# A change to a kernel

A Trainium2 kernel in raw Bass. Each change is traced through the code before it is run; then its result is given, and at the end why.

## The inputs

From the reference program:

~~~python
D_MODEL = 1024
BATCH = 1
SEQ = 1024
DEPTH = 1
DEC_BATCH = 8
DEC_SEQ = 8
PAST_LEN = 2048
PAGE_SIZE = 128
ATTN_HEADS = 8
HEAD_DIM = 64
ATTN_WIDTH = ATTN_HEADS * HEAD_DIM
N_KV_HEADS = 2
KV_GROUP = ATTN_HEADS // N_KV_HEADS
IDX_HEADS = 8
IDX_DIM = 64
INDEX_TOPK = 256
ROPE_THETA = 500000.0
Q_BLOCK = 128
CONV_CH = D_MODEL - ATTN_WIDTH
CONV_WIDTH = 31
D_FF = 4 * D_MODEL
RMS_EPS = 1e-6
LN_EPS = 1e-5
IN_SIZES = (ATTN_WIDTH, N_KV_HEADS * HEAD_DIM, N_KV_HEADS * HEAD_DIM,
            IDX_HEADS * IDX_DIM, IDX_DIM, IDX_HEADS, CONV_CH, CONV_CH)
D_IN = sum(IN_SIZES)
kernel_name = 'hymba_conformer_dsa_decoder_step'
_drawn_inputs = setup_inputs
def setup_inputs(seed: int = 0) -> dict:
    key = jax.random.key(seed)
    ks = jax.random.split(key, 24)
    n_pages = PAST_LEN // PAGE_SIZE
    n_used = DEC_BATCH * n_pages
    n_pool = n_used + n_used // 4
    nrm = jax.random.normal
    f32 = jnp.float32
    page_table = jax.random.permutation(ks[0], n_pool)[:n_used].reshape(DEC_BATCH, n_pages).astype(jnp.int32)
    return {
        'x_prompt': nrm(ks[1], (BATCH, SEQ, D_MODEL), f32),
        'x_sample': nrm(ks[2], (DEC_BATCH, DEC_SEQ, D_MODEL), f32),
        'cache_k': nrm(ks[3], (DEPTH, n_pool, PAGE_SIZE, N_KV_HEADS, HEAD_DIM), f32),
        'cache_v': nrm(ks[4], (DEPTH, n_pool, PAGE_SIZE, N_KV_HEADS, HEAD_DIM), f32),
        'cache_idx_k': nrm(ks[5], (DEPTH, n_pool, PAGE_SIZE, IDX_DIM), f32),
        'state_conv': 0.5 * nrm(ks[6], (DEPTH, DEC_BATCH, CONV_WIDTH - 1, CONV_CH), f32),
        'page_table': page_table,
        'norm_mix_pre': 1.0 + 0.05 * nrm(ks[7], (DEPTH, D_MODEL), f32),
        'w_in': nrm(ks[8], (DEPTH, D_MODEL, D_IN), f32) * D_MODEL ** -0.5,
        'conv_dw_w': nrm(ks[9], (DEPTH, CONV_WIDTH, CONV_CH), f32) * CONV_WIDTH ** -0.5,
        'conv_dw_b': 0.02 * nrm(ks[10], (DEPTH, CONV_CH), f32),
        'conv_ln_g': 1.0 + 0.05 * nrm(ks[11], (DEPTH, CONV_CH), f32),
        'conv_ln_b': 0.02 * nrm(ks[12], (DEPTH, CONV_CH), f32),
        'w_out': nrm(ks[13], (DEPTH, ATTN_WIDTH + CONV_CH, D_MODEL), f32) * (ATTN_WIDTH + CONV_CH) ** -0.5,
        'norm_mix_post': 1.0 + 0.05 * nrm(ks[14], (DEPTH, D_MODEL), f32),
        'norm_mlp_pre': 1.0 + 0.05 * nrm(ks[15], (DEPTH, D_MODEL), f32),
        'w_up': nrm(ks[16], (DEPTH, D_MODEL, D_FF), f32) * D_MODEL ** -0.5,
        'w_down': nrm(ks[17], (DEPTH, D_FF, D_MODEL), f32) * D_FF ** -0.5,
        'norm_mlp_post': 1.0 + 0.05 * nrm(ks[18], (DEPTH, D_MODEL), f32),
    }
def setup_inputs(seed=0):
    import zlib
    import numpy as np
    out = dict(_drawn_inputs(seed))
    spreads = {}
    factors = {'conv_ln_b': 3.777}
    for name, (base, spread) in spreads.items():
        noise = np.random.default_rng([zlib.crc32(name.encode()), seed]).standard_normal(out[name].shape)
        drawn = base * np.exp(spread * noise) if base else spread * noise
        out[name] = __import__('jax').numpy.asarray(drawn.astype(out[name].dtype))
    for name, factor in factors.items():
        out[name] = (out[name] * factor).astype(out[name].dtype)
    return out
~~~

## The kernel

This version passes the check below. Parts that the changes do not touch are left out, as marked.

~~~python
from contextlib import ExitStack
import numpy as np
import concourse.bass as bass
from concourse import mybir
F32 = mybir.dt.float32
BF16 = mybir.dt.bfloat16
U32 = mybir.dt.uint32
I32 = mybir.dt.int32
ALU = mybir.AluOpType
ACT = mybir.ActivationFunctionType
AX_X = mybir.AxisListType.X
P = 128
D = 1024
KC = D // P
SEQ = 1024
NB = 8
NT = 8
T = SEQ + NB * NT
RT = SEQ // P + 1
PAST = 2048
PAGE = 128
NPG = PAST // PAGE
RUN = PAST // P
KEYS = PAST + NT
HD = 64
NH = 8
NKV = 2
GRP = NH // NKV
TOPK = 256
CCH = 512
CC = CCH // P
CW = 31
# ... lines 33 to 37 left out
LN_EPS = 1e-5
# ... lines 39 to 46 left out
TCH = ((0, 384), (384, 384), (768, T - 768))
def rows_of(i):
    return P if i < RT - 1 else NB * NT
def key_chunks(n):
    return [(s, min(512, n - s)) for s in range(0, n, 512)]
SEL_BLOCKS = [i for i in range(SEQ // P) if P * (i + 1) > TOPK]
SC_OFF = {}
_o = 0
for _i in SEL_BLOCKS:
    SC_OFF[_i] = _o
    _o += P * (_i + 1)
SC_COLS = _o
# ... lines 59 to 67 stand in the diff
        ps = whole.enter_context(nc.psum_tensor("ps", [P, 8, 512], F32))
        bank = [ps[:, i, :] for i in range(8)]
        def sb_in(stack, name, shape, dt=F32):
            return stack.enter_context(nc.sbuf_tensor(name, shape, dt))
        def sem(name):
            return whole.enter_context(nc.semaphore(name))
        m = {}
        m["identf"] = sb_in(whole, "identf", [P, P])
        m["identb"] = sb_in(whole, "identb", [P, P], BF16)
# ... lines 77 to 81 left out
        with ExitStack() as qkv:
# ... lines 83 to 93 left out
            with ExitStack() as st:
# ... lines 95 to 97 left out
                with ExitStack() as s2:
                    phase_project(nc, s2, sem, sb_in, ps, bank, m, a, out)
                with ExitStack() as s2:
                    phase_select(nc, s2, sem, sb_in, ps, bank, m, a, out)
            with ExitStack() as st:
                phase_attend(nc, st, sem, sb_in, ps, bank, m, a, out)
        with ExitStack() as st:
            phase_out_mlp(nc, st, sem, sb_in, ps, bank, m, a, out)
def phase_project(nc, st, sem, sb_in, ps, bank, m, a, out):
    identf, hT, wring, gvec, neghalf = m["identf"], m["hT"], m["wring"], m["gvec"], m["neghalf"]
    NPAIR = NB // 2
# ... lines 109 to 145 left out
    s_z = sem("p_z")
# ... lines 147 to 156 left out
    s_kt = sem("p_kt")
    s_ke = sem("p_ke")
# ... lines 159 to 163 left out
    s_se = sem("p_se")
# ... lines 165 to 186 left out
    with nc.Block() as block:
# ... lines 188 to 285 left out
            def normalise(i):
                n = rows_of(i)
                act.wait_ge(s_rs, i + 1)
                nc.scalar.activation(x[0:n, i % 2, :], x[0:n, i % 2, :], ACT.Copy,
                                     scale=rstd[0:n, i:i + 1]).then_inc(s_xn, 1)
# ... lines 291 to 303 left out
            def take_pages(e):
                act.wait_ge(s_kt, e + 1)
                pr, q = e // (NPG // 4), e % (NPG // 4)
                nc.scalar.copy(kiS[:, pr, q * 512:(q + 1) * 512], bank[2 + e % 2]).then_inc(s_ke, 1)
# ... lines 308 to 372 left out
                last = nc.tensor.matmul(bank[W_EVENT % 2][:, pr * NH:(pr + 1) * NH], m["rep"][:, pr, :],
                                        wi[0:NB * NT, RT - 1, :], start=True, stop=True)
            last.then_inc(s_tr, 1)
            def turn_pages(e):
                pr, q = e // (NPG // 4), e % (NPG // 4)
                pe.wait_ge(s_br, pr + 1)
                if e >= 2:
                    pe.wait_ge(s_ke, e - 1)
                for j in range(4):
                    last = nc.tensor.transpose(bank[2 + e % 2][:, j * P:(j + 1) * P], braid[:, 4 * q + j, :, :],
                                               identf[:])
                last.then_inc(s_kt, 1)
# ... lines 385 to 414 left out
        def _(dve):
# ... lines 416 to 434 left out
                    last = nc.vector.tensor_copy(m["kT"][:, cols], src[:, 1, :])
# ... lines 436 to 449 left out
            for b2 in range(2):
                for h2 in range(2):
                    src = qiT[h2 * HD:(h2 + 1) * HD, :, SEQ:T].rearrange("p c (r b t) -> p r c b t", b=2, t=NT)
                    dst = bqi[b2 * HD:(b2 + 1) * HD, :, b2, :, :].rearrange("p r (c h) t -> p r c h t", h=2)
                    last = nc.vector.tensor_copy(dst[:, :, :, h2, :], src[:, :, :, b2, :])
                src = kiT[b2 * HD:(b2 + 1) * HD, SEQ:T].rearrange("p (r b t) -> p r b t", b=2, t=NT)
# ... lines 456 to 477 left out
            for c, (s, n) in enumerate(key_chunks(KEYS)):
                dve.wait_ge(s_sw, NPAIR * (c + 1))
                if s < PAST:
                    nc.vector.tensor_copy(scoresS[:, s:s + n], bank[c % 2][0:NB * NT, 0:n]).then_inc(s_se, 1)
                else:
                    nc.vector.tensor_tensor(scoresS[:, s:s + n], bank[c % 2][0:NB * NT, 0:n], limS[:],
                                            ALU.min).then_inc(s_se, 1)
def phase_select(nc, st, sem, sb_in, ps, bank, m, a, out):
    identf, hT, wring, gvec = m["identf"], m["hT"], m["wring"], m["gvec"]
    moT, mask, maskS, scoresS = m["moT"], m["mask"], m["maskS"], m["scoresS"]
# ... lines 488 to 492 left out
    gate = sb_in(st, "gate", [P, 2, 384])
# ... lines 494 to 517 left out
    s_c = sem("s_c")
# ... lines 519 to 528 left out
    s_t = sem("s_t")
# ... lines 530 to 533 left out
    s_z = sem("s_z")
# ... lines 535 to 539 left out
    s_um = sem("s_um")
    s_un = sem("s_un")
    CONSTS = 6
# ... lines 543 to 554 stand in the diff
        def _(sp):
            wr = a["w_rows"].rearrange("(k p) n -> p k n", p=P)
            wu = a["w_u"].rearrange("(k p) n -> p k n", p=P)
            for name, dst in (("bits", bits), ("allones", allones), ("start", start), ("goal", goal),
                              ("causal", causal), ("cs", cs)):
                sp.dma_start(dst[:], a[name]).then_inc(s_c, 16)
# ... lines 561 to 569 left out
            for b in range(NB):
                sp.dma_start(out["conv_s"][b, HIST - NT:HIST, :], tail[b * NT:(b + 1) * NT, 1, :]).then_inc(s_ho, 16)
            sp.wait_ge(s_ho, 16 * (2 + NB))
# ... lines 573 to 578 stand in the diff
                zz = z[0:n, i % 3, :].rearrange("p (h d) -> p h d", d=HD)
                x1, x2 = zz[:, :, 0:HALF], zz[:, :, HALF:ROT]
                cos = cs[0:n, 0, i, :].unsqueeze(1).broadcast_to([n, NH, HALF])
                sin = cs[0:n, 1, i, :].unsqueeze(1).broadcast_to([n, NH, HALF])
# ... lines 583 to 586 left out
                nc.gpsimd.tensor_tensor(t[0], x1, cos, ALU.mult).then_inc(s_ro, 1)
                nc.gpsimd.tensor_tensor(t[1], x2, sin, ALU.mult).then_inc(s_ro, 1)
                nc.gpsimd.tensor_tensor(t[2], x2, cos, ALU.mult).then_inc(s_ro, 1)
                nc.gpsimd.tensor_tensor(t[3], x1, sin, ALU.mult).then_inc(s_ro, 1)
# ... lines 591 to 593 left out
                nc.gpsimd.tensor_tensor(x2, t[2], t[3], ALU.add).then_inc(s_rot, 1)
            for q, (n, c) in enumerate(uunits):
                t0, w = TCH[n]
# ... lines 597 to 609 left out
        def _(act):
# ... lines 611 to 616 left out
            def take_q(i):
                n = rows_of(i)
                act.wait_ge(s_z, i + 1)
                if i >= 3:
                    act.wait_ge(s_tq, i - 2)
                nc.scalar.copy(z[0:n, i % 3, :], bank[2 + i % 6][0:n, 0:QC]).then_inc(s_ze, 1)
            def take_u(q):
                n, c = uunits[q]
                t0, w = TCH[n]
                wp = min(w, SEQ - t0)
                b0 = 2 + 2 * (q % 3)
# ... lines 628 to 635 left out
            for it in range(BITS):
                act.wait_ge(s_cand, it + 1)
                for j in ACT_SETS:
                    n, sc, mk = sets[j]
                    last = nc.scalar.activation(mk, sc, ACT.Sign, bias=cand[0:n, j:j + 1].bitcast(F32),
                                                accum_out=count[0:n, j:j + 1])
# ... lines 642 to 705 left out
        def _(dve):
# ... lines 707 to 718 left out
            def count_all(which, against, op):
                for j in which:
                    n, sc, mk = sets[j]
                    last = nc.vector.tensor_scalar(mk, sc, against[0:n, j:j + 1].bitcast(F32), None, op, ALU.add,
                                                   accum_out=count[0:n, j:j + 1])
# ... lines 724 to 740 left out
                    nc.vector.tensor_scalar(m["qT"][:, :, i * P:i * P + n],
                                            bank[i % 2].rearrange("p (c t) -> p c t", c=4)[:, :, 0:n], SCALE, None,
                                            ALU.mult).then_inc(s_tqe, 1)
# ... lines 744 to 779 left out
            nc.vector.tensor_scalar(need[:], count[:], -1.0, float(TOPK), ALU.mult, ALU.add).then_inc(s_t, 1)
            dve.wait_ge(s_t, 1)
            for j, (n, sc, mk) in enumerate(sets):
# ... lines 783 to 790 left out
                last.then_inc(s_t, 1)
                dve.wait_ge(s_t, 5 * j + 2)
                nc.vector.tensor_tensor_scan(order[0:n, 0:w], tie[0:n, 0:w], tie[0:n, 0:w], 0.0, ALU.add,
                                             ALU.max).then_inc(s_t, 1)
                dve.wait_ge(s_t, 5 * j + 3)
                nc.vector.scalar_tensor_tensor(out=tie[0:n, 0:w], in0=order[0:n, 0:w], scalar=need[0:n, j:j + 1],
                                               in1=tie[0:n, 0:w], op0=ALU.is_le, op1=ALU.mult).then_inc(s_t, 1)
                dve.wait_ge(s_t, 5 * j + 4)
                for s, dst, _ in parts:
                    last = nc.vector.tensor_tensor(dst, dst, shaped(tie, s), ALU.add)
                last.then_inc(s_t, 1)
                dve.wait_ge(s_t, 5 * j + 5)
                nc.vector.tensor_scalar(mk, mk, BIG, -BIG, ALU.mult, ALU.add).then_inc(s_t, 1)
                dve.wait_ge(s_t, 5 * j + 6)
def phase_attend(nc, st, sem, sb_in, ps, bank, m, a, out):
    gvec, neghalf, u, us = m["gvec"], m["neghalf"], m["u"], m["us"]
    conv = m["moT"][:, CC:KC, :]
    identf, identb, moT, mask, maskS = m["identf"], m["identb"], m["moT"], m["mask"], m["maskS"]
    qT, kT, v, repb = m["qT"], m["kT"], m["v"], m["repb"]
    NPAIR = NB // 2
    NBLK = SEQ // P
# ... lines 812 to 816 left out
    kpage = sb_in(st, "kpage", [P, 2, RUN * P])
    vpage = sb_in(st, "vpage", [P, 2, 2, RUN * P])
    kpT = sb_in(st, "kpT", [P, 2, PAST])
    vnew = sb_in(st, "vnew", [NT, NB, P])
    bq = sb_in(st, "bq", [P, NB, NKV, GRP, NT])
    probS = sb_in(st, "probS", [P, KEYS])
    probST = sb_in(st, "probST", [P, NPG + 1, P])
    sm = sb_in(st, "sm", [P, 3, NPAIR])
# ... lines 825 to 847 stand in the diff
    s_at = sem("a_at")
    s_am = sem("a_am")
    s_kt = sem("a_kt")
    s_ke = sem("a_ke")
    s_ss = sem("a_ss")
    s_sm = sem("a_sm")
    s_sp = sem("a_sp")
    s_st = sem("a_st")
    s_se = sem("a_se")
    s_so = sem("a_so")
    s_sn = sem("a_sn")
    s_sa = sem("a_sa")
    s_sx = sem("a_sx")
    s_sf = sem("a_sf")
    s_cv = sem("a_cv")
    s_sum = sem("a_sum")
    s_cen = sem("a_cen")
    s_sq = sem("a_sq")
# ... lines 866 to 871 stand in the diff
    heads = [(i, g, kv) for i in range(NBLK) for g in range(GRP) for kv in range(NKV)]
# ... lines 873 to 879 stand in the diff
            sp.dma_start(dw[:], a["dw"]).then_inc(s_c, 16)
            sp.dma_start(ones[:], a["ones"]).then_inc(s_c, 16)
            for b in range(NB):
                sp.dma_start(vnew[:, b, :], v[b * NT:(b + 1) * NT, RT - 1, :]).then_inc(s_vn, 16)
        @block.gpsimd
        def _(pool):
            def load(cache, dst, b, s):
                pool.indirect_dma_start(out=dst, out_offset=None,
# ... lines 888 to 933 stand in the diff
                if j >= 3:
                    act.wait_ge(s_t, turns_before[j - 2])
                if j % NH == 0 and i >= 2:
                    act.wait_ge(s_ri, i - 1)
                nc.scalar.activation(prob[:, j % 3, 0:n],
                                     ps[:, 2 * (j % 2):2 * (j % 2) + 2, :].rearrange("p b n -> p (b n)")[:, 0:n],
                                     ACT.Exp, bias=mx[:, j % 4:j % 4 + 1],
# ... lines 941 to 962 stand in the diff
                    if q >= 2:
                        act.wait_ge(s_done, q - 1)
                    y = conv[:, c, t0:t0 + w]
# ... lines 966 to 1028 stand in the diff
                    pe.wait_ge(s_p, j - 1)
                for c, (s, n) in enumerate(key_chunks(P * (i + 1))):
                    o = bank[2 * (j % 2) + c][:, 0:n]
                    nc.tensor.matmul(o, identb[:], mask[:, MK_OFF[i] + s:MK_OFF[i] + s + n], start=True, stop=False)
                    last = nc.tensor.matmul(o, qT[kv * HD:(kv + 1) * HD, g, i * P:(i + 1) * P],
                                            kT[kv * HD:(kv + 1) * HD, s:s + n], start=False, stop=True)
                last.then_inc(s_s, 1)
            def turn(j):
                pe.wait_ge(s_p, j + 1)
# ... lines 1038 to 1053 stand in the diff
                for b in range(i + 1):
                    last = nc.tensor.matmul(bank[6 + i % 2][:, h * HD:(h + 1) * HD], probT[:, j % 2, b, :],
                                            v[:, b, kv * HD:(kv + 1) * HD], start=(b == 0), stop=(b == i))
                last.then_inc(s_o, 1)
            def turn_out(i):
                pe.wait_ge(s_ao, i + 1)
                for g in range(GRP):
                    last = nc.tensor.transpose(bank[6 + i % 2][:, g * P:(g + 1) * P],
                                               ao[:, i % 2, g, :, :].rearrange("p k d -> p (k d)"), identf[:])
                last.then_inc(s_at, 1)
            for j in range(len(heads) + 2):
                if j < len(heads):
                    scores(j)
                if 1 <= j <= len(heads):
                    turn(j - 1)
                if j >= 2:
                    values(j - 2)
# ... lines 1071 to 1093 stand in the diff
            def convolve(n):
                for k in range(taps[0], min(taps[0] + n, CC * CW)):
                    c, j = divmod(k, CW)
                    for part, (o, src) in enumerate((
                            (conv[:, c, 0:SEQ], u[:, c, j:j + SEQ]),
                            (conv[:, c, SEQ:T].rearrange("p (b t) -> p b t", t=NT), us[:, c, :, j:j + NT]))):
                        if j == 0:
                            nc.vector.tensor_scalar(o, src, dw[:, c, 0:1], gvec[:, 2 * KC + c:2 * KC + c + 1],
                                                    ALU.mult, ALU.add).then_inc(s_cv, 1)
                        else:
                            dve.wait_ge(s_cv, 2 * k + part - 1)
# ... lines 1105 to 1144 stand in the diff
                dve.wait_ge(s_ri, i + 1)
                dve.wait_ge(s_o, NH * (i + 1))
                if i >= 2:
                    dve.wait_ge(s_at, i - 1)
                nc.vector.tensor_tensor(ao[:, i % 2, :, :, :].rearrange("p g k d -> p (g k) d"),
                                        bank[6 + i % 2].rearrange("p (h d) -> p h d", d=HD),
                                        rinv[:, i % 2, :].unsqueeze(2).broadcast_to([P, NH, HD]),
                                        ALU.mult).then_inc(s_ao, 1)
            def place(i):
# ... lines 1154 to 1159 stand in the diff
                    n = P * (i + 1)
                    dve.wait_ge(s_s, j + 1)
                    if j >= 4:
                        dve.wait_ge(s_p, j - 3)
# ... lines 1164 to 1174 stand in the diff
                    if (j - 2) % NH == 4 and (j - 2) // NH >= 1:
# ... lines 1176 to 1200 stand in the diff
    FG = 4
    NG = FF // P // FG
    NTC = len(TCH)
    xhi = sb_in(st, "xhi", [P, KC, T], F32R)
    xlo = sb_in(st, "xlo", [P, KC, T], F32R)
# ... lines 1206 to 1231 left out
    s_o = sem("o_o")
# ... lines 1233 to 1242 left out
    s_t = sem("o_t")
# ... lines 1244 to 1261 left out
    UPS, DNS = FG * NTC, KC * NTC
    UPG = 2 * FG
    NBK = 6
# ... lines 1265 to 1280 left out
    with nc.Block() as block:
        @block.sync
        def _(sp):
            def load(n, par, src, w):
                if not (isinstance(n, int) and n < 2):
                    sp.wait_ge(s_wlo, n - 1)
                sp.dma_start(wraw[:, par, :].rearrange("p (k n) -> p k n", n=w), src).then_inc(s_raw[par], 16)
# ... lines 1288 to 1576 left out
    rep = np.zeros((NB * NT, NB // 2, P), f)
    for pr in range(NB // 2):
# ... lines 1579 to 1616 left out
    cols = lambda x: x.reshape(-1, P).T
# ... lines 1618 to 1650 left out
~~~

## The check

Each version is built for the chip and then run in the instruction-level simulator with its race detector on. The run must end, and the outputs must be finite and agree with the reference within bounds. A version can fail by a data race, a semaphore race, a deadlock, NaN or inf, wrong values, a read of memory that it has not written, or a refusal by the build. The simulator fills memory that was never written with NaN and refuses most reads of bytes that still belong to an earlier tile.

## Change 1, to the kernel above

~~~diff
--- before.py
+++ after.py
@@ -59,9 +59,8 @@
 MK_OFF = [P * (i * (i + 1) // 2) for i in range(SEQ // P)]
 MK_COLS = P * (SEQ // P) * (SEQ // P + 1) // 2
 ACT_SETS = (2, 5, 6)
-SIDE_PACE = 1.3
-CONV_SAMPLED = 13
-CONV_PROMPT = (0, 0, 1, 1, 1, 2, 2, 2)
+SIDE_PACE = {"q": 1.5, "u": 2.2}
+CONV_PROMPT = (1, 1, 1, 1, 2, 2, 3, 3)
 NSET = len(SEL_BLOCKS) + 1
 def build(nc, a, out):
     with ExitStack() as whole:
@@ -543,12 +542,13 @@
     BITS = 31
     uunits = [(n, c) for n in range(len(TCH)) for c in range(CC)]
     side = [("q", i) for i in range(RT)] + [("u", q) for q in range(len(uunits))]
-    behind = {}
-    for k, unit in enumerate(side):
-        behind.setdefault(min(BITS - 1, int((k + 1) * SIDE_PACE) + 1), []).append(unit)
-    turn_behind = {}
-    for i in range(RT):
-        turn_behind.setdefault(min(BITS - 1, int((i + 1) * SIDE_PACE) + 3), []).append(i)
+    behind, turn_behind, passed = {}, {}, 0.0
+    for unit in side:
+        passed += SIDE_PACE[unit[0]]
+        behind.setdefault(min(BITS - 1, int(passed) + 1), []).append(unit)
+        if unit[0] == "q":
+            late = SIDE_PACE["q"] * RT if unit[1] >= RT - 3 else passed
+            turn_behind.setdefault(min(BITS - 1, int(late) + 3), []).append(unit[1])
     HEV = 2
     with nc.Block() as block:
         @block.sync
@@ -573,6 +573,8 @@
         @block.gpsimd
         def _(pool):
             nc.gpsimd.memset(u[:, :, 0:HIST], 0.0)
+            nc.gpsimd.tensor_copy(m["repb"][:], m["rep"][:])
+            nc.gpsimd.tensor_copy(m["identb"][:], identf[:])
             pool.wait_ge(s_c, 16 * CONSTS)
             for i in range(RT):
                 n = rows_of(i)
@@ -825,23 +827,25 @@
     aoS = sb_in(st, "aoS", [P, 2, P])
     dw = sb_in(st, "dw", [P, CC, CW])
     ones = sb_in(st, "ones", [P, P])
-    prob = vpage[:].rearrange("p s b n -> p (s b n)")[:, 0:3 * SEQ].rearrange("p (s n) -> p s n", s=3)
-    probT = kpage[:].rearrange("p s n -> p (s n)")[:, 0:2 * SEQ].rearrange("p (s b t) -> p s b t", s=2, b=NBLK)
+    lnv = sb_in(st, "lnv", [P, 2, RT])
+    spread = sb_in(st, "spread", [P, 3, P])
+    gate = sb_in(st, "gate_ln", [P, 2, 384])
+    prob = kpT[:].rearrange("p s n -> p (s n)")[:, 0:3 * SEQ].rearrange("p (s n) -> p s n", s=3)
+    probT = probST[:].rearrange("p j t -> p (j t)")[:, 0:2 * SEQ].rearrange("p (s b t) -> p s b t", s=2, b=NBLK)
     sq = u[:, :, 0:384]
-    rs = kpT[:, 0, 0:2 * 384].rearrange("p (s n) -> p s n", s=2)
-    gate = kpT[:, 1, 0:2 * 384].rearrange("p (s n) -> p s n", s=2)
+    ln_wide = bank[7][:, 0:384]
+    ln_var = bank[7][:, 384:384 + RT]
     s_c = sem("a_c")
     s_vn = sem("a_vn")
     s_z = sem("a_z")
     s_bq = sem("a_bq")
-    s_rb = sem("a_rb")
     s_kp = [sem(f"a_kp{i}") for i in range(2)]
     s_vp = [sem(f"a_vp{i}") for i in range(2)]
     s_s = sem("a_s")
     s_m = sem("a_m")
     s_p = sem("a_p")
     s_t = sem("a_t")
-    s_e = [sem("a_ed"), sem("a_ea")]
+    s_e = sem("a_e")
     s_o = sem("a_o")
     s_ri = sem("a_ri")
     s_ao = sem("a_ao")
@@ -866,6 +870,8 @@
     s_var = sem("a_var")
     s_ve = sem("a_ve")
     s_rs = sem("a_rs")
+    s_dg = sem("a_dg")
+    s_bc = sem("a_bc")
     s_nm = sem("a_nm")
     s_y = sem("a_y")
     s_done = sem("a_done")
@@ -873,7 +879,8 @@
     turns = [(j, b0, min(4, i + 1 - b0)) for j, (i, g, kv) in enumerate(heads) for b0 in range(0, i + 1, 4)]
     turns_before = [len([1 for t in turns if t[0] < j]) for j in range(len(heads) + 1)]
     SP_TURNS = (NPG + 1 + 3) // 4
-    KEV = NB * NPG // 4
+    PT = 2 * NPG // 4
+    ln_tiles = [[i for i in range(RT) if t0 <= i * P < t0 + w] for t0, w in TCH]
     with nc.Block() as block:
         @block.sync
         def _(sp):
@@ -888,46 +895,41 @@
                                         in_=cache.rearrange("a (q r) c -> (a q) (r c)", r=RUN),
                                         in_offset=bass.IndirectOffsetOnAxis(ap=page_row[:, b:b + 1], axis=0)
                                         ).then_inc(s, 16)
+            nc.gpsimd.memset(bq[:], 0.0).then_inc(s_z, 1)
             for b in range(2):
                 load(a["cache_k"], kpage[:, b, :], b, s_kp[b])
-            nc.gpsimd.memset(bq[:], 0.0).then_inc(s_z, 1)
-            nc.gpsimd.tensor_copy(repb[:], m["rep"][:]).then_inc(s_rb, 1)
-            nc.gpsimd.tensor_copy(identb[:], identf[:]).then_inc(s_rb, 1)
             for b in range(4):
                 load(a["cache_v"], vpage[:, b // 2, b % 2, :], b, s_vp[b // 2])
-            for b in range(2, NB):
-                pool.wait_ge(s_kt, NPG // 4 * (b - 1))
-                load(a["cache_k"], kpage[:, b % 2, :], b, s_kp[b % 2])
-                if b >= 4:
-                    pool.wait_ge(s_so, b // 2 - 1)
-                    load(a["cache_v"], vpage[:, b // 2 % 2, b % 2, :], b, s_vp[b // 2 % 2])
-            for n, (t0, w) in enumerate(TCH):
+            def inverse_sigma(n):
                 pool.wait_ge(s_ve, n + 1)
-                nc.gpsimd.tensor_tensor(rs[:, n % 2, 0:w], rs[:, n % 2, 0:w], neghalf[:].broadcast_to([P, w]),
+                tiles = ln_tiles[n]
+                r = rows_of(tiles[-1])
+                if r < P:
+                    nc.gpsimd.tensor_tensor(lnv[0:r, 1, tiles[-1]:tiles[-1] + 1], lnv[0:r, 0, tiles[-1]:tiles[-1] + 1],
+                                            neghalf[0:r, :], ALU.pow)
+                    tiles = tiles[:-1]
+                cols = slice(tiles[0], tiles[-1] + 1)
+                nc.gpsimd.tensor_tensor(lnv[:, 1, cols], lnv[:, 0, cols], neghalf[:].broadcast_to([P, len(tiles)]),
                                         ALU.pow).then_inc(s_rs, 1)
-        def take_turn(eng, copy, e):
-            j, b0, nb = turns[e]
-            eng.wait_ge(s_t, e + 1)
-            if j >= 2:
-                eng.wait_ge(s_o, j - 1)
-            copy(probT[:, j % 2, b0:b0 + nb, :], bank[4 + e % 2].rearrange("p (b t) -> p b t", t=P)[:, 0:nb, :]
-                 ).then_inc(s_e[e % 2], 1)
+            for k in range(NPAIR + 1):
+                if 1 <= k < NPAIR:
+                    inverse_sigma(k - 1)
+                for b in range(2 * k + 2, min(2 * k + 4, NB)):
+                    pool.wait_ge(s_kt, NPG // 4 * (b - 1))
+                    load(a["cache_k"], kpage[:, b % 2, :], b, s_kp[b % 2])
+                for b in range(2 * k + 2, min(2 * k + 4, NB)):
+                    if b >= 4:
+                        pool.wait_ge(s_so, b // 2 - 1)
+                        load(a["cache_v"], vpage[:, b // 2 % 2, b % 2, :], b, s_vp[b // 2 % 2])
         @block.scalar
         def _(act):
-            def take_pages(e):
-                act.wait_ge(s_kt, e + 1)
-                b, q = e // (NPG // 4), e % (NPG // 4)
-                if b >= 2 and q == 0:
-                    act.wait_ge(s_ss, b // 2)
-                nc.scalar.copy(kpT[:, b % 2, q * 512:(q + 1) * 512], bank[6 + e % 2]).then_inc(s_ke, 1)
-            for pr in range(NPAIR):
-                for e in range(2 * NPG // 4 * pr, 2 * NPG // 4 * (pr + 1)):
-                    take_pages(e)
-                act.wait_ge(s_sm, pr + 1)
-                if pr >= 1:
-                    act.wait_ge(s_st, SP_TURNS * pr)
-                nc.scalar.activation(probS[:], ps[:, 0:5, :].rearrange("p b n -> p (b n)")[:, 0:KEYS], ACT.Exp,
-                                     bias=sm[:, 0, pr:pr + 1], accum_out=sm[:, 1, pr:pr + 1]).then_inc(s_sp, 1)
+            def take_turn(e):
+                j, b0, nb = turns[e]
+                act.wait_ge(s_t, e + 1)
+                if j >= 2:
+                    act.wait_ge(s_o, j - 1)
+                nc.scalar.copy(probT[:, j % 2, b0:b0 + nb, :],
+                               bank[4 + e % 2].rearrange("p (b t) -> p b t", t=P)[:, 0:nb, :]).then_inc(s_e, 1)
             for j, (i, g, kv) in enumerate(heads):
                 n = P * (i + 1)
                 act.wait_ge(s_m, j + 1)
@@ -941,22 +943,23 @@
                                      accum_out=rsum[:, i % 2, g * NKV + kv:g * NKV + kv + 1]).then_inc(s_p, 1)
                 if j >= 1:
                     for e in range(turns_before[j - 1], turns_before[j]):
-                        if e % 2 == 1:
-                            take_turn(act, nc.scalar.copy, e)
+                        take_turn(e)
             for e in range(turns_before[len(heads) - 1], len(turns)):
-                if e % 2 == 1:
-                    take_turn(act, nc.scalar.copy, e)
-            for n, (t0, w) in enumerate(TCH):
+                take_turn(e)
+            def take_pages(e):
+                act.wait_ge(s_kt, e + 1)
+                b, q = e // (NPG // 4), e % (NPG // 4)
+                if b >= 2 and q == 0:
+                    act.wait_ge(s_ss, b // 2)
+                nc.scalar.copy(kpT[:, b % 2, q * 512:(q + 1) * 512], bank[5 + e % 2]).then_inc(s_ke, 1)
+            def squares(n):
+                t0, w = TCH[n]
                 act.wait_ge(s_cen, n + 1)
                 if n >= 1:
                     act.wait_ge(s_var, n)
                 nc.scalar.activation(sq[:, :, 0:w], conv[:, :, t0:t0 + w], ACT.Square).then_inc(s_sq, 1)
-                act.wait_ge(s_var, n + 1)
-                if n >= 2:
-                    act.wait_ge(s_nm, n - 1)
-                nc.scalar.activation(rs[:, n % 2, 0:w], bank[2 + n % 2][:, 0:w], ACT.Copy, scale=1.0 / CCH,
-                                     bias=LN_EPS).then_inc(s_ve, 1)
-            for n, (t0, w) in enumerate(TCH):
+            def swish(n):
+                t0, w = TCH[n]
                 act.wait_ge(s_nm, n + 1)
                 for c in range(CC):
                     q = n * CC + c
@@ -966,63 +969,29 @@
                     g, b = gvec[:, 2 * KC + CC + c:2 * KC + CC + c + 1], gvec[:, 2 * KC + 2 * CC + c:2 * KC + 2 * CC + c + 1]
                     nc.scalar.activation(gate[:, q % 2, 0:w], y, ACT.Sigmoid, scale=g, bias=b)
                     nc.scalar.activation(y, y, ACT.Identity, scale=g, bias=b).then_inc(s_y, 1)
+            for e in range(PT):
+                if e == 0:
+                    act.wait_ge(s_t, len(turns))
+                take_pages(e)
+            for k in range(NPAIR + 1):
+                if k + 1 < NPAIR:
+                    for e in range(PT * (k + 1), PT * (k + 1) + 2):
+                        take_pages(e)
+                if k < NPAIR:
+                    act.wait_ge(s_sm, k + 1)
+                    if k >= 1:
+                        act.wait_ge(s_st, SP_TURNS * k)
+                    nc.scalar.activation(probS[:], ps[:, 0:5, :].rearrange("p b n -> p (b n)")[:, 0:KEYS], ACT.Exp,
+                                         bias=sm[:, 0, k:k + 1], accum_out=sm[:, 1, k:k + 1]).then_inc(s_sp, 1)
+                if k + 1 < NPAIR:
+                    for e in range(PT * (k + 1) + 2, PT * (k + 2)):
+                        take_pages(e)
+                if 1 <= k < NPAIR:
+                    squares(k - 1)
+                if k >= 2:
+                    swish(k - 2)
         @block.tensor
         def _(pe):
-            pe.wait_ge(s_bq, 2)
-            pe.wait_ge(s_rb, 2)
-            pe.wait_ge(s_vn, 16 * NB)
-            def turn_pages(pr):
-                for e in range(2 * NPG // 4 * pr, 2 * NPG // 4 * (pr + 1)):
-                    b, q = e // (NPG // 4), e % (NPG // 4)
-                    pe.wait_ge(s_kp[b % 2], 16 * (b // 2 + 1))
-                    if e >= 2:
-                        pe.wait_ge(s_ke, e - 1)
-                    if e % (2 * NPG // 4) < 2 and pr >= 1:
-                        pe.wait_ge(s_se, SP_TURNS * pr)
-                        pe.wait_ge(s_sf, 2 * pr)
-                    for j in range(4):
-                        last = nc.tensor.transpose(bank[6 + e % 2][:, j * P:(j + 1) * P],
-                                                   kpage[:, b % 2, (4 * q + j) * P:(4 * q + j + 1) * P],
-                                                   identf[:])
-                    last.then_inc(s_kt, 1)
-            for pr in range(NPAIR):
-                turn_pages(pr)
-                pe.wait_ge(s_ke, 2 * NPG // 4 * (pr + 1))
-                if pr >= 1:
-                    pe.wait_ge(s_sp, pr)
-                for c, (s, n) in enumerate(key_chunks(KEYS)):
-                    nc.tensor.matmul(bank[c][:, 0:n], repb[:, pr, :], maskS[:, s:s + n], start=True, stop=False,
-                                     skip_group_check=True)
-                    for b2 in range(2):
-                        b = 2 * pr + b2
-                        keys = kpT[:, b2, s:s + n] if s < PAST else kT[:, SEQ + b * NT:SEQ + (b + 1) * NT]
-                        last = nc.tensor.matmul(bank[c][b2 * HD:(b2 + 1) * HD, 0:n],
-                                                bq[:, b, :, :, :].rearrange("p k g t -> p (k g t)"), keys,
-                                                start=False, stop=True, skip_group_check=True)
-                last.then_inc(s_ss, 1)
-                pe.wait_ge(s_sp, pr + 1)
-                for q in range(SP_TURNS):
-                    e = SP_TURNS * pr + q
-                    if e >= 2:
-                        pe.wait_ge(s_se, e - 1)
-                    for j in range(4 * q, min(4 * q + 4, NPG + 1)):
-                        w = P if j < NPG else NT
-                        last = nc.tensor.transpose(bank[5 + e % 2][0:w, (j % 4) * P:(j % 4 + 1) * P],
-                                                   probS[:, j * P:j * P + w], identf[:])
-                    last.then_inc(s_st, 1)
-                pe.wait_ge(s_se, SP_TURNS * (pr + 1))
-                pe.wait_ge(s_vp[pr % 2], 16 * 2 * (pr // 2 + 1))
-                for b2 in range(2):
-                    for j in range(NPG + 1):
-                        w = P if j < NPG else NT
-                        vals = vpage[:, pr % 2, b2, j * P:(j + 1) * P] if j < NPG else vnew[:, 2 * pr + b2, :]
-                        last = nc.tensor.matmul(bank[7][b2 * HD:(b2 + 1) * HD, 0:P],
-                                                probST[0:w, j, b2 * HD:(b2 + 1) * HD], vals,
-                                                start=(j == 0), stop=(j == NPG))
-                last.then_inc(s_so, 1)
-                pe.wait_ge(s_sn, pr + 1)
-                nc.tensor.transpose(bank[7][:, P:2 * P], aoS[:, pr % 2, :], identf[:]).then_inc(s_sa, 1)
-            pe.wait_ge(s_sf, 2 * NPAIR)
             def scores(j):
                 i, g, kv = heads[j]
                 if j >= 2:
@@ -1038,16 +1007,14 @@
                 for e in range(turns_before[j], turns_before[j + 1]):
                     _, b0, nb = turns[e]
                     if e >= 2:
-                        pe.wait_ge(s_e[e % 2], e // 2)
+                        pe.wait_ge(s_e, e - 1)
                     for b in range(nb):
                         last = nc.tensor.transpose(bank[4 + e % 2][:, b * P:(b + 1) * P],
                                                    prob[:, j % 3, (b0 + b) * P:(b0 + b + 1) * P], identf[:])
                     last.then_inc(s_t, 1)
             def values(j):
                 i, g, kv = heads[j]
-                for par in range(2):
-                    pe.wait_ge(s_e[par], len([e for e in range(turns_before[j + 1]) if e % 2 == par])) \
-                        if turns_before[j + 1] > par else None
+                pe.wait_ge(s_e, turns_before[j + 1])
                 if j % NH == 0 and i >= 2:
                     pe.wait_ge(s_am, i - 1)
                 h = g * NKV + kv
@@ -1071,23 +1038,107 @@
                     if (j - 2) % NH == 2 and (j - 2) // NH >= 1:
                         turn_out((j - 2) // NH - 1)
             turn_out(NBLK - 1)
-            pe.wait_ge(s_c, 16 * 2)
-            pe.wait_ge(s_cv, 2 * CC * CW)
-            for n, (t0, w) in enumerate(TCH):
-                if n >= 2:
-                    pe.wait_ge(s_cen, n - 1)
+            def turn_pages(pr):
+                for e in range(PT * pr, PT * (pr + 1)):
+                    b, q = e // (NPG // 4), e % (NPG // 4)
+                    pe.wait_ge(s_kp[b % 2], 16 * (b // 2 + 1))
+                    if e >= 2:
+                        pe.wait_ge(s_ke, e - 1)
+                    if e % PT < 2 and pr >= 2:
+                        pe.wait_ge(s_se, SP_TURNS * (pr - 1))
+                    for j in range(4):
+                        last = nc.tensor.transpose(bank[5 + e % 2][:, j * P:(j + 1) * P],
+                                                   kpage[:, b % 2, (4 * q + j) * P:(4 * q + j + 1) * P],
+                                                   identf[:])
+                    last.then_inc(s_kt, 1)
+            def pair_scores(pr):
+                pe.wait_ge(s_ke, PT * (pr + 1))
+                if pr >= 1:
+                    pe.wait_ge(s_sp, pr)
+                for c, (s, n) in enumerate(key_chunks(KEYS)):
+                    nc.tensor.matmul(bank[c][:, 0:n], repb[:, pr, :], maskS[:, s:s + n], start=True, stop=False,
+                                     skip_group_check=True)
+                    for b2 in range(2):
+                        b = 2 * pr + b2
+                        keys = kpT[:, b2, s:s + n] if s < PAST else kT[:, SEQ + b * NT:SEQ + (b + 1) * NT]
+                        last = nc.tensor.matmul(bank[c][b2 * HD:(b2 + 1) * HD, 0:n],
+                                                bq[:, b, :, :, :].rearrange("p k g t -> p (k g t)"), keys,
+                                                start=False, stop=True, skip_group_check=True)
+                last.then_inc(s_ss, 1)
+            def pair_values(pr):
+                pe.wait_ge(s_sp, pr + 1)
+                pe.wait_ge(s_ke, PT * min(pr + 2, NPAIR))
+                for q in range(SP_TURNS):
+                    e = SP_TURNS * pr + q
+                    if e >= 2:
+                        pe.wait_ge(s_se, e - 1)
+                    for j in range(4 * q, min(4 * q + 4, NPG + 1)):
+                        w = P if j < NPG else NT
+                        last = nc.tensor.transpose(bank[5 + e % 2][0:w, (j % 4) * P:(j % 4 + 1) * P],
+                                                   probS[:, j * P:j * P + w], identf[:])
+                    last.then_inc(s_st, 1)
+                pe.wait_ge(s_se, SP_TURNS * (pr + 1))
+                pe.wait_ge(s_vp[pr % 2], 16 * 2 * (pr // 2 + 1))
+                if pr >= 1:
+                    pe.wait_ge(s_cen, pr)
+                for b2 in range(2):
+                    for j in range(NPG + 1):
+                        w = P if j < NPG else NT
+                        vals = vpage[:, pr % 2, b2, j * P:(j + 1) * P] if j < NPG else vnew[:, 2 * pr + b2, :]
+                        last = nc.tensor.matmul(bank[7][b2 * HD:(b2 + 1) * HD, 0:P],
+                                                probST[0:w, j, b2 * HD:(b2 + 1) * HD], vals,
+                                                start=(j == 0), stop=(j == NPG))
+                last.then_inc(s_so, 1)
+            def channel_sums(n):
+                t0, w = TCH[n]
+                pe.wait_ge(s_cv, 2 * CC * CW)
+                if n >= 1:
+                    pe.wait_ge(s_nm, n)
                 for c in range(CC):
-                    last = nc.tensor.matmul(bank[n % 2][:, 0:w], ones[:], conv[:, c, t0:t0 + w],
+                    last = nc.tensor.matmul(ln_wide[:, 0:w], ones[:], conv[:, c, t0:t0 + w],
                                             start=(c == 0), stop=(c == CC - 1))
                 last.then_inc(s_sum, 1)
-            for n, (t0, w) in enumerate(TCH):
+            def row_squares(n):
                 pe.wait_ge(s_sq, n + 1)
-                if n >= 2:
-                    pe.wait_ge(s_ve, n - 1)
-                for c in range(CC):
-                    last = nc.tensor.matmul(bank[2 + n % 2][:, 0:w], ones[:], sq[:, c, 0:w],
-                                            start=(c == 0), stop=(c == CC - 1))
+                pe.wait_ge(s_sn, n + 2)
+                for q, i in enumerate(ln_tiles[n]):
+                    r = rows_of(i)
+                    for c in range(CC):
+                        last = nc.tensor.matmul(ln_var[0:r, i:i + 1], sq[:, c, q * P:q * P + r], ones[:, 0:1],
+                                                start=(c == 0), stop=(c == CC - 1))
                 last.then_inc(s_var, 1)
+            def spread_sigma(n):
+                pe.wait_ge(s_dg, n + 1)
+                for q, i in enumerate(ln_tiles[n]):
+                    r = rows_of(i)
+                    last = nc.tensor.matmul(ln_wide[:, q * P:q * P + r], ones[0:r, :], spread[0:r, q, 0:r],
+                                            start=True, stop=True)
+                last.then_inc(s_bc, 1)
+            pe.wait_ge(s_e, len(turns))
+            pe.wait_ge(s_p, len(heads))
+            pe.wait_ge(s_am, NBLK)
+            pe.wait_ge(s_bq, 2)
+            pe.wait_ge(s_vn, 16 * NB)
+            turn_pages(0)
+            for k in range(NPAIR + 1):
+                if k < NPAIR:
+                    pair_scores(k)
+                if k >= 1:
+                    pe.wait_ge(s_sf, 2 * k)
+                if k >= 2:
+                    pe.wait_ge(s_ve, k - 1)
+                    spread_sigma(k - 2)
+                if 1 <= k < NPAIR:
+                    channel_sums(k - 1)
+                if k + 1 < NPAIR:
+                    turn_pages(k + 1)
+                if k < NPAIR:
+                    pair_values(k)
+                if 1 <= k < NPAIR:
+                    row_squares(k - 1)
+                if k < NPAIR:
+                    pe.wait_ge(s_sn, k + 1)
+                    nc.tensor.transpose(bank[7][:, P:2 * P], aoS[:, k % 2, :], identf[:]).then_inc(s_sa, 1)
         @block.vector
         def _(dve):
             taps = [0]
@@ -1105,40 +1156,6 @@
                             nc.vector.scalar_tensor_tensor(out=o, in0=src, scalar=dw[:, c, j:j + 1], in1=o,
                                                            op0=ALU.mult, op1=ALU.add).then_inc(s_cv, 1)
                     taps[0] = k + 1
-            dve.wait_ge(s_z, 1)
-            for kv in range(NKV):
-                rows = slice(kv * HD, (kv + 1) * HD)
-                nc.vector.tensor_copy(bq[rows, :, kv, :, :].rearrange("p b g t -> p g b t"),
-                                      qT[rows, :, SEQ:T].rearrange("p g (b t) -> p g b t", t=NT)).then_inc(s_bq, 1)
-            dve.wait_ge(s_c, 16 * 2)
-            for pr in range(NPAIR):
-                convolve(CONV_SAMPLED)
-                dve.wait_ge(s_ss, pr + 1)
-                nc.vector.tensor_reduce(sm[:, 0, pr:pr + 1], ps[:, 0:5, :].rearrange("p b n -> p (b n)")[:, 0:KEYS],
-                                        AX_X, ALU.max, negate=True).then_inc(s_sm, 1)
-                for q in range(SP_TURNS):
-                    e = SP_TURNS * pr + q
-                    dve.wait_ge(s_st, e + 1)
-                    if q == 0 and pr >= 1:
-                        dve.wait_ge(s_so, pr)
-                    nj = min(4, NPG + 1 - 4 * q)
-                    w = P if nj > 1 else NT
-                    nc.vector.tensor_copy(probST[0:w, 4 * q:4 * q + nj, :],
-                                          bank[5 + e % 2].rearrange("p (b t) -> p b t", t=P)[0:w, 0:nj, :]
-                                          ).then_inc(s_se, 1)
-                dve.wait_ge(s_sp, pr + 1)
-                nc.vector.reciprocal(sm[:, 2, pr:pr + 1], sm[:, 1, pr:pr + 1]).then_inc(s_sx, 1)
-                dve.wait_ge(s_sx, pr + 1)
-                dve.wait_ge(s_so, pr + 1)
-                nc.vector.tensor_scalar(aoS[:, pr % 2, :], bank[7][:, 0:P], sm[:, 2, pr:pr + 1], None,
-                                        ALU.mult).then_inc(s_sn, 1)
-                dve.wait_ge(s_sa, pr + 1)
-                for kv in range(NKV):
-                    rows = slice(kv * HD, (kv + 1) * HD)
-                    src = bank[7][rows, P:2 * P].rearrange("p (b k g t) -> p b k g t", b=2, k=NKV, g=GRP)
-                    dst = moT[rows, 0:GRP, SEQ + 2 * pr * NT:SEQ + 2 * (pr + 1) * NT].rearrange(
-                        "p g (b t) -> p b g t", b=2)
-                    nc.vector.tensor_copy(dst, src[:, :, kv, :, :]).then_inc(s_sf, 1)
             def finish(i):
                 dve.wait_ge(s_p, NH * (i + 1))
                 nc.vector.reciprocal(rinv[:, i % 2, :], rsum[:, i % 2, :]).then_inc(s_ri, 1)
@@ -1154,6 +1171,7 @@
                 dve.wait_ge(s_at, i + 1)
                 nc.vector.tensor_copy(moT[:, 0:GRP, i * P:(i + 1) * P],
                                       bank[6 + i % 2].rearrange("p (g t) -> p g t", t=P)).then_inc(s_am, 1)
+            dve.wait_ge(s_c, 16 * 2)
             for j in range(len(heads) + 2):
                 if j < len(heads):
                     i, g, kv = heads[j]
@@ -1164,11 +1182,7 @@
                     nc.vector.tensor_reduce(mx[:, j % 4:j % 4 + 1],
                                             ps[:, 2 * (j % 2):2 * (j % 2) + 2, :].rearrange("p b n -> p (b n)")[:, 0:n],
                                             AX_X, ALU.max, negate=True).then_inc(s_m, 1)
-                if 1 <= j <= len(heads):
-                    for e in range(turns_before[j - 1], turns_before[j]):
-                        if e % 2 == 0:
-                            take_turn(dve, nc.vector.tensor_copy, e)
-                    convolve(CONV_PROMPT[heads[j - 1][0]])
+                    convolve(CONV_PROMPT[i])
                 if j >= 2:
                     if (j - 2) % NH == 1 and (j - 2) // NH >= 1:
                         finish((j - 2) // NH - 1)
@@ -1176,25 +1190,93 @@
                         place((j - 2) // NH - 1)
             finish(NBLK - 1)
             place(NBLK - 1)
-            convolve(CC * CW)
-            for n, (t0, w) in enumerate(TCH):
+            dve.wait_ge(s_z, 1)
+            for kv in range(NKV):
+                rows = slice(kv * HD, (kv + 1) * HD)
+                nc.vector.tensor_copy(bq[rows, :, kv, :, :].rearrange("p b g t -> p g b t"),
+                                      qT[rows, :, SEQ:T].rearrange("p g (b t) -> p g b t", t=NT)).then_inc(s_bq, 1)
+            def normalise(n):
+                t0, w = TCH[n]
+                dve.wait_ge(s_bc, n + 1)
+                nc.vector.tensor_tensor(conv[:, :, t0:t0 + w], conv[:, :, t0:t0 + w],
+                                        ln_wide[:, 0:w].unsqueeze(1).broadcast_to([P, CC, w]),
+                                        ALU.mult).then_inc(s_nm, 1)
+            def centre(n):
+                t0, w = TCH[n]
                 dve.wait_ge(s_sum, n + 1)
                 for c in range(CC):
                     y = conv[:, c, t0:t0 + w]
-                    last = nc.vector.scalar_tensor_tensor(out=y, in0=bank[n % 2][:, 0:w], scalar=-1.0 / CCH, in1=y,
+                    last = nc.vector.scalar_tensor_tensor(out=y, in0=ln_wide[:, 0:w], scalar=-1.0 / CCH, in1=y,
                                                           op0=ALU.mult, op1=ALU.add)
                 last.then_inc(s_cen, 1)
-            for n, (t0, w) in enumerate(TCH):
+            def variance(n):
+                dve.wait_ge(s_var, n + 1)
+                tiles = ln_tiles[n]
+                for rows, cols in ((P, slice(tiles[0], min(tiles[-1] + 1, RT - 1))),
+                                   (rows_of(RT - 1), slice(RT - 1, tiles[-1] + 1))):
+                    if cols.start < cols.stop:
+                        last = nc.vector.tensor_scalar(lnv[0:rows, 0, cols], ln_var[0:rows, cols], 1.0 / CCH, LN_EPS,
+                                                       ALU.mult, ALU.add)
+                last.then_inc(s_ve, 1)
+            def on_diagonal(n):
                 dve.wait_ge(s_rs, n + 1)
-                nc.vector.tensor_tensor(conv[:, :, t0:t0 + w], conv[:, :, t0:t0 + w],
-                                        rs[:, n % 2, 0:w].unsqueeze(1).broadcast_to([P, CC, w]),
-                                        ALU.mult).then_inc(s_nm, 1)
-            for n, (t0, w) in enumerate(TCH):
+                if n >= 1:
+                    dve.wait_ge(s_bc, n)
+                for q, i in enumerate(ln_tiles[n]):
+                    r = rows_of(i)
+                    last = nc.vector.tensor_scalar(spread[0:r, q, 0:r], identf[0:r, 0:r], lnv[0:r, 1, i:i + 1], None,
+                                                   ALU.mult)
+                last.then_inc(s_dg, 1)
+            def swish_product(n):
+                t0, w = TCH[n]
                 for c in range(CC):
                     q = n * CC + c
                     dve.wait_ge(s_y, q + 1)
                     y = conv[:, c, t0:t0 + w]
                     nc.vector.tensor_tensor(y, y, gate[:, q % 2, 0:w], ALU.mult).then_inc(s_done, 1)
+            for k in range(NPAIR + 1):
+                if k < NPAIR:
+                    dve.wait_ge(s_ss, k + 1)
+                    nc.vector.tensor_reduce(sm[:, 0, k:k + 1], ps[:, 0:5, :].rearrange("p b n -> p (b n)")[:, 0:KEYS],
+                                            AX_X, ALU.max, negate=True).then_inc(s_sm, 1)
+                if k == 0:
+                    convolve(CC * CW)
+                if k >= 2:
+                    normalise(k - 2)
+                if 1 <= k < NPAIR:
+                    centre(k - 1)
+                if k < NPAIR:
+                    for q in range(SP_TURNS):
+                        e = SP_TURNS * k + q
+                        dve.wait_ge(s_st, e + 1)
+                        if q == 0 and k >= 1:
+                            dve.wait_ge(s_so, k)
+                        if e == 0:
+                            dve.wait_ge(s_o, len(heads))
+                        nj = min(4, NPG + 1 - 4 * q)
+                        w = P if nj > 1 else NT
+                        nc.vector.tensor_copy(probST[0:w, 4 * q:4 * q + nj, :],
+                                              bank[5 + e % 2].rearrange("p (b t) -> p b t", t=P)[0:w, 0:nj, :]
+                                              ).then_inc(s_se, 1)
+                if k >= 2:
+                    swish_product(k - 2)
+                if k < NPAIR:
+                    dve.wait_ge(s_sp, k + 1)
+                    nc.vector.reciprocal(sm[:, 2, k:k + 1], sm[:, 1, k:k + 1]).then_inc(s_sx, 1)
+                    dve.wait_ge(s_sx, k + 1)
+                    dve.wait_ge(s_so, k + 1)
+                    nc.vector.tensor_scalar(aoS[:, k % 2, :], bank[7][:, 0:P], sm[:, 2, k:k + 1], None,
+                                            ALU.mult).then_inc(s_sn, 1)
+                    dve.wait_ge(s_sa, k + 1)
+                    for kv in range(NKV):
+                        rows = slice(kv * HD, (kv + 1) * HD)
+                        src = bank[7][rows, P:2 * P].rearrange("p (b k g t) -> p b k g t", b=2, k=NKV, g=GRP)
+                        dst = moT[rows, 0:GRP, SEQ + 2 * k * NT:SEQ + 2 * (k + 1) * NT].rearrange(
+                            "p g (b t) -> p b g t", b=2)
+                        nc.vector.tensor_copy(dst, src[:, :, kv, :, :]).then_inc(s_sf, 1)
+                if 1 <= k < NPAIR:
+                    variance(k - 1)
+                    on_diagonal(k - 1)
 def phase_out_mlp(nc, st, sem, sb_in, ps, bank, m, a, out):
     identf, moT, gvec, neghalf = m["identf"], m["moT"], m["gvec"], m["neghalf"]
     F32R = mybir.dt.float32r
~~~

### Trace

1. Hunks, in the diff's order.
 - Constants: `SIDE_PACE` becomes a dict, `CONV_SAMPLED` goes, `CONV_PROMPT` changes.
 - phase_select: `behind` and `turn_behind` are rebuilt from accumulated pace. Pool gains two copies into `repb` and `identb`.
 - phase_attend buffers: `lnv`, `spread` and `gate` are new tensors. `prob` moves onto `kpT`, `probT` onto `probST`, and `ln_wide`/`ln_var` sit in bank 7. `s_rb` goes, `s_e` becomes one semaphore, `s_dg` and `s_bc` are new. `PT` replaces `KEV`, and `ln_tiles` is new.
 - Pool: K and V loads are interleaved with `inverse_sigma`.
 - Act: the prompt heads run first, then pages, exps, squares and swish.
 - PE: the prompt runs first, then a skewed pair loop using banks 0-4, 5/6 and 7.
 - DVE: the prompt runs first, then bq, then the pair loop with the layer norm.

2. Pacing in phase_select. q unit i has passed = 1.5(i+1): i=0 lands at 2, i=5 at 10, i=8 at 14. Turns: i=0 at 4, i=5 at 12, and i=6,7,8 all at int(13.5)+3 = 16. Could `take_q(8)` at 14 starve on `act.wait_ge(s_tq, i - 2)` = 6? Turns 0..5 are behind bit 12, so that count arrives. u units start at 15.7, key 16, and the later ones clamp at 30. The Act and DVE lines that walk these dicts are left out, so nothing further can be said of them.

3. `repb` and `identb` copies. Sources `m["rep"]` and `identf` are already used in phase_project. The destinations are read in phase_attend, in a later Block, with no semaphore. `memset(u[:, :, 0:HIST])` beside them is written in the same Block, with no semaphore either, and read by `convolve` in phase_attend. Both copies are SBUF to SBUF on Pool, so the operands are legal.

4. Space. New bytes per partition: lnv 72, spread 1536, gate 3072, together 4680. The full total cannot be formed because allocations are left out. The aliases fit: `kpT` has 4096 columns for 3072, `probST` has 2176 for 2048, and bank 7 uses 384+9 = 393 of 512.

5. Prompt part: slots and waits.
 - Turn e writes bank 4+e%2 after `s_e >= e-1`, which means copy e-2 is done. Act alone increments `s_e`, in order.
 - Copy e of head j writes probT slot j%2 after `s_o >= j-1`, so values(j-2) is done.
 - prob slot j%3 waits `s_t >= turns_before[j-2]`, so the turns of head j-3 are done.
 - Could PE and Act block each other here? At iteration j, turn(j-1) needs copies of head j-2, which Act issues after exp j-1. values(j-2) needs the same copies, and these need only values up to j-4. Progress holds.
 - DVE convolves 8·(1+1+1+1+2+2+3+3) = 112 of 124 taps. It waits `s_c >= 32` first, and k=0 finishes the rest.

6. Handover to the sampled part.
 - Are kpT bytes overwritten while prob is read? `act.wait_ge(s_t, len(turns))` before page 0 closes that.
 - Is probST overwritten while probT is read? DVE waits `s_o >= len(heads)` at e == 0.
 - Banks 0-7: PE waits `s_e` for all turns, `s_p` for all heads and `s_am >= 8`. Banks 0-3 are read by the max before each exp. 4/5 are covered by `s_e`, and 6/7 by `s_am`.
 - `bq` follows `s_z` on DVE, and PE waits `s_bq >= 2`.

7. PE, k=0. `turn_pages(0)` covers e=0..7, b=0,1, with `s_kp` thresholds of 16, which the first loads meet. pair_scores(0) waits `s_ke >= 8`. turn_pages(1) covers e=8..15, b=2,3, thresholds 16·(2//2+1) = 32. Pool at k=0 loads b=2,3 after `s_kt >= 4` and `>= 8`, both from turn_pages(0), so they arrive. Act takes pages 8,9, waits `s_sm >= 1`, runs the exp and takes pages 10..15. pair_values(0) waits `s_ke >= 16` and completes. `s_sn`, `s_sa` and `s_sf` reach 1, 1 and 2. Pair 0 goes through.

8. Bank 7 at k=1. channel_sums(0) follows `s_sf >= 2`, so the reads of columns 0:128 and 128:256 are done. pair_values(1) waits `s_cen >= 1` before writing bank 7. row_squares(0) waits `s_sn >= 2`. spread_sigma(0), at k=2, waits `s_ve >= 1`. channel_sums(1) waits `s_nm >= 1`. Engine overlap on the bank is fenced. A `start=True` clears has_written bits over the bank but leaves the data, as the Trainium skill's PSUM page says, and each group finishes before the next starts, so `ln_var` keeps its values.

9. Does Pool at k=1 keep up with PE at k=1? Pool runs, in order:
 - `if 1 <= k < NPAIR: inverse_sigma(k - 1)`, whose first line is `pool.wait_ge(s_ve, n + 1)`, so `s_ve >= 1`;
 - only then `for b in range(2 * k + 2, min(2 * k + 4, NB))`, giving b=4,5 into kpage.

 PE at k=1 runs pair_scores(1), `s_sf >= 2`, channel_sums(0), turn_pages(2), pair_values(1), row_squares(0). turn_pages(2) starts with e=16, b=4, and `pe.wait_ge(s_kp[b % 2], 16 * (b // 2 + 1))` asks `s_kp[0] >= 48`.

10. Who gives `s_kp[0]` its 48? Loads of b=0, b=2 and b=4 each add 16. Before Pool's k=1 loads, only b=0 and b=2 are issued, leaving it at 32. So PE stops at turn_pages(2) until Pool loads b=4.

11. Who gives `s_ve` its first increment? Only `last.then_inc(s_ve, 1)` in `variance(n)`. DVE calls variance(0) at the end of k=1, where it first waits `s_var >= 1`. Only `row_squares(0)` on PE increments `s_var`, and it stands after turn_pages(2) and pair_values(1) in PE's k=1. The cycle is Pool (`s_ve >= 1`) → DVE → PE row_squares(0) → PE turn_pages(2) (`s_kp[0] >= 48`) → Pool's load of b=4.

12. Could another path break it? DVE at k=1 stalls even earlier, on `s_st >= 6`, since pair_values(1) follows turn_pages(2). Act at k=1 waits in `take_pages(16)` on `s_kt >= 17`. Neither adds to `s_ve` or `s_kp`. The initial K loads are only b=0,1, and SP loads no page. Pool's own stream is sequential, so the indirect DMA behind the wait is not issued. No timing changes this.

13. Remaining places. The new Pool ops read `lnv` and `neghalf`, both SBUF. `spread` is written by DVE before spread_sigma through `s_dg`. `sq` overwrites `u` only after `s_cen`, which follows all 248 `s_cv` increments. No fault is found in these.

14. Weighing. The printed lines before pair 1 show no race or unwritten read. The cycle in steps 9 to 11 is reached on every schedule, with PE, Pool, DVE and Act all stopped at k=1 of the pair loop. The forecast is a deadlock.

Verdict before the run: it deadlocks (chance of passing: 3 in 100).

### Result

The version deadlocked.

~~~text
DeadlockException: Deadlock detected!
simulate(): machine quiescent with 6 timeline(s) still parked — deadlock:
  Core 0: PL waits for DVE, DVE waits for PE, PE waits for PL.
  The program has branches, so an instruction said to be still to come may never run.
  Core 0: PL is stuck at I-3291 (TensorTensor, kernel.py:912): a_ve (Sem192) is 0 and must be >= 1. DVE I-6424 (TensorScalarPtr, kernel.py:1218) would add 1, but comes 11 instructions after I-6405, where DVE is stuck; 2 more instructions would add to it.
  Core 0: DVE is stuck at I-6405 (EventSemaphore, just before kernel.py:1258): a_st (Sem180) is 5 and must be >= 6. PE I-5293 (Matmult, kernel.py:1077) would add 1, but comes 44 instructions after I-5239, where PE is stuck; 14 more instructions would add to it.
  Core 0: PE is stuck at I-5239 (EventSemaphore, just before kernel.py:1050): a_kp0 (Sem161) is 32 and must be >= 48. PL I-3295 (DMACopy, kernel.py:894) would add 16, but comes 2 instructions after I-3291, where PL is stuck; 1 more instruction would add to it.
  Core 0: SP is stuck at I-6538 (EventSemaphore, just before kernel.py:1369): barrier_Pool_Activation_PE_DVE_SP_release (Sem97) is 0 and must be >= 1. PL I-6541 (EventSemaphore, just before kernel.py:1401) would add 4, but comes 23 instructions after I-3291, where PL is stuck; 1 more instruction would add to it.
  ... the rest is left out
~~~

## Trying a fix

Steps 9 to 11 found it: `a_ve` 0 of 1 at PL's `TensorTensor` is `inverse_sigma(0)`; `a_kp0` 32 of 48 is PE before page b=4; `a_st` 5 of 6 is step 12's DVE stall. Pool's loads must precede its sigma wait.

~~~diff
--- before.py
+++ after.py
@@ -913,6 +913,4 @@
                                         ALU.pow).then_inc(s_rs, 1)
             for k in range(NPAIR + 1):
-                if 1 <= k < NPAIR:
-                    inverse_sigma(k - 1)
                 for b in range(2 * k + 2, min(2 * k + 4, NB)):
                     pool.wait_ge(s_kt, NPG // 4 * (b - 1))
@@ -922,4 +920,6 @@
                         pool.wait_ge(s_so, b // 2 - 1)
                         load(a["cache_v"], vpage[:, b // 2 % 2, b % 2, :], b, s_vp[b // 2 % 2])
+                if 1 <= k < NPAIR:
+                    inverse_sigma(k - 1)
         @block.scalar
         def _(act):
~~~

At k=1 the loads wait for `s_kt` 12 and 16 and `s_so` 1, all given by PE at k=0. At k=2 they wait for 20, 24 and 2, given at k=1 before `row_squares(0)` matters to anyone else. `inverse_sigma(k - 1)` still precedes `on_diagonal(k - 1)`'s need. No count or space changes. The layer norm code past `row_squares(0)` has not yet run, so a hidden fault there is the remaining risk. Chance of passing: 86 in 100.

The patched version passed the check.

The pass confirms that the cycle is gone and that later pairs run to the end; the patched version was not run on a chip. It cures the fault and keeps the interleaving. "Pool's loads must precede its sigma wait" is too wide: only the K loads of the same trip must (b=4 and b=5 before `inverse_sigma(0)`, b=6 and b=7 before `inverse_sigma(1)`), since pair_values(1) uses V pages 2 and 3, and pair_values(2) uses V pages 4 and 5. "Past `row_squares(0)`" should include it and Act's `squares(0)`: PE stopped before the one, and by the code Act waits in `take_pages(16)` before the other. Loads at k=2 still stand behind `inverse_sigma(0)`, whose suppliers at k=1 need none of them.

## Why change 1 failed

The deciding rule comes from the code: each engine's stream is sequential, and a wait stops what follows it. Before the change, Pool issued all its page loads ahead of its first `pool.wait_ge(s_ve, n + 1)`, so no load depended on the layer norm.

A chip would hang too: unsatisfiable semaphore waits are what the Trainium skill's page on debugging hangs names as a cause. Not run on a chip.

The trace in hindsight. The forecast of a deadlock was right, and by the real cause. Steps 9 to 11 decided it. Step 12's DVE stop agrees with the message; its Act stop at `s_kt >= 17` recounts correctly, but the printed part of the message does not show Act. Step 2 left open the lines that walk the pacing dicts, which are not printed. The patched version keeps the pacing, the aliases and the bank 7 sharing, so the check accepts those on the simulator; their behaviour on a chip is not run.

To carry over. When work on one engine is interleaved across skewed loop stages, run each engine's trips in order until every stage has begun, and check that no prefetch stands behind a wait whose supplier, through the other engines, needs that same prefetch.
